# A change to a kernel

A Trainium2 kernel in raw Bass. Each change is traced through the code before it is run; then its result is given, and at the end why.

## The inputs

From the reference program:

~~~python
D_MODEL = 1024
BATCH = 1
SEQ = 2048
DEPTH = 1
N_MIXERS = 4
BLOCK = 128
EPS = 1e-6
SB_HEADS = 16
SB_HEAD_DIM = D_MODEL // SB_HEADS
SB_WIDTH = SB_HEADS * SB_HEAD_DIM
GM_WIDTH = 2 * D_MODEL
GM_CHUNK = 128
GM_GROUPS = 16
CV_WIDTH = 2 * D_MODEL
CV_KERNEL = 31
FX_HEADS = 16
FX_HEAD_DIM = D_MODEL // FX_HEADS
FX_WIDTH = FX_HEADS * FX_HEAD_DIM
kernel_name = "hybrid_sb_gmlp_conv_fox_trunk"
_drawn_inputs = setup_inputs
def setup_inputs(seed: int = 0) -> dict:
    key = jax.random.key(seed)
    ks = iter(jax.random.split(key, 32))
    nA, nB, nC, nD = _layer_counts()
    f32 = jnp.float32
    def nrm(shape, scale):
        return jax.random.normal(next(ks), shape, f32) * scale
    def gain(n, width):
        return 1.0 + nrm((n, width), 0.02)
    d_in = D_MODEL ** -0.5
    return {
        "x": nrm((BATCH, SEQ, D_MODEL), 1.0),
        "a_norm": gain(nA, D_MODEL),
        "a_w_in": nrm((nA, D_MODEL, 4 * SB_WIDTH), d_in),
        "a_w_out": nrm((nA, SB_WIDTH, D_MODEL), SB_WIDTH ** -0.5),
        "b_norm": gain(nB, D_MODEL),
        "b_w_in": nrm((nB, D_MODEL, 3 * GM_WIDTH), d_in),
        "b_v_ln_g": gain(nB, GM_WIDTH),
        "b_v_ln_b": nrm((nB, GM_WIDTH), 0.02),
        "b_w_s": nrm((nB, GM_GROUPS, GM_CHUNK, GM_CHUNK), GM_CHUNK ** -0.5),
        "b_b_s": 1.0 + nrm((nB, GM_GROUPS, GM_CHUNK), 0.1),
        "b_w_out": nrm((nB, GM_WIDTH, D_MODEL), GM_WIDTH ** -0.5),
        "c_norm": gain(nC, D_MODEL),
        "c_w_in": nrm((nC, D_MODEL, 3 * CV_WIDTH), d_in),
        "c_conv_w": nrm((nC, CV_KERNEL, CV_WIDTH), CV_KERNEL ** -0.5),
        "c_conv_b": nrm((nC, CV_WIDTH), 0.02),
        "c_ln_g": gain(nC, CV_WIDTH),
        "c_ln_b": nrm((nC, CV_WIDTH), 0.02),
        "c_w_out": nrm((nC, CV_WIDTH, D_MODEL), CV_WIDTH ** -0.5),
        "d_norm": gain(nD, D_MODEL),
        "d_w_in": nrm((nD, D_MODEL, 4 * FX_WIDTH + FX_HEADS), d_in),
        "d_b_f": 3.0 + nrm((nD, FX_HEADS), 0.5),
        "d_w_out": nrm((nD, FX_WIDTH, D_MODEL), FX_WIDTH ** -0.5),
        "final_norm": 1.0 + nrm((D_MODEL,), 0.02),
    }
def setup_inputs(seed=0):
    import zlib
    import numpy as np
    out = dict(_drawn_inputs(seed))
    spreads = {}
    factors = {'a_norm': 4.658, 'final_norm': 2.825}
    for name, (base, spread) in spreads.items():
        noise = np.random.default_rng([zlib.crc32(name.encode()), seed]).standard_normal(out[name].shape)
        drawn = base * np.exp(spread * noise) if base else spread * noise
        out[name] = __import__('jax').numpy.asarray(drawn.astype(out[name].dtype))
    for name, factor in factors.items():
        out[name] = (out[name] * factor).astype(out[name].dtype)
    return out
~~~

## The kernel

This version passes the check below. Parts that the changes do not touch are left out, as marked.

~~~python
import concourse.bass as bass
from concourse import mybir
from contextlib import ExitStack
F32 = mybir.dt.float32
F32R = mybir.dt.float32r
BF16 = mybir.dt.bfloat16
ALU = mybir.AluOpType
ACT = mybir.ActivationFunctionType
P = 128
S = 2048
D = 1024
H = 16
DH = D // H
KT = D // P
NB = S // P
CH = 512
NC = S // CH
CB = CH // P
EPS = 1e-6
Z_SCALE = DH ** -0.5
HD = D // 2
HH = H // 2
GB = 2
GT = GB * P
SCRATCH = 1024
KB = 1024
AT_IDENT = SCRATCH + 128
AT_HT_HI = AT_IDENT + 512
AT_HT_LO = AT_HT_HI + 64 * KB
BASE = AT_HT_LO + 64 * KB
AT_W = [(BASE + 8 * KB * b, BASE + 8 * KB * b + 4 * KB) for b in range(2)]
AT_Y = BASE + 16 * KB
AT_Q = [BASE + 86 * KB, BASE + 92 * KB]
AT_U = BASE + 32 * KB
AT_RT = BASE + 56 * KB
AT_DV = BASE + 72 * KB
AT_PAIR = BASE + 80 * KB
AT_OST = BASE + 82 * KB
AT_MADE = [BASE + at * KB for at in (84, 85, 91)]
AT_MASK = BASE + 88 * KB
AT_VT = BASE + 90 * KB
AT_SMALL = AT_VT + 512
AT_WV = [(BASE, BASE + 16 * KB), (BASE + 32 * KB, BASE + 48 * KB)]
AT_XT = [BASE + 64 * KB, BASE + 68 * KB, BASE + 72 * KB]
AT_XROW = [BASE + 76 * KB, BASE + 84 * KB]
AT_VST = BASE + 80 * KB
AT_JUNK = BASE + 92 * KB
AT_VFIRST = AT_U + 16 * KB
AT_WSTAGE = [(BASE + a * KB, BASE + b * KB) for a, b in ((16, 24), (20, 28), (84, 76))]
RW = len(AT_WSTAGE)
AT_WO_HI = AT_HT_HI
AT_WO_LO = AT_HT_LO
AT_SLOT = [(AT_HT_HI + 32 * KB, AT_HT_HI + 40 * KB, AT_HT_LO + 32 * KB),
           (AT_HT_HI + 48 * KB, AT_HT_HI + 56 * KB, AT_HT_LO + 48 * KB)]
AT_SLOT += [(BASE + at * KB, BASE + (at + 8) * KB, BASE + (at + 16) * KB) for at in (0, 24, 48)]
AT_XAGAIN = [AT_HT_LO + 40 * KB, AT_HT_LO + 44 * KB, BASE + 72 * KB, BASE + 76 * KB]
AT_NORM_ROW = AT_HT_LO + 56 * KB
AT_JUNK2 = AT_HT_LO + 60 * KB
AT_STAT2 = AT_HT_LO + 62 * KB
def place(nc, name, shape, dt, offset):
    return nc.alloc_sbuf_tensor_at(name, shape, dt, offset=offset)
def as_f32(ap):
    return ap.bitcast(F32)
QPM = 3 * KT
LAST_G = KT - 2
def column_tiles():
    tiles = []
    for i in range(KT):
        tiles += [("k", i), ("q", i)]
        if i >= 2:
            tiles.append(("g", i - 2))
    return tiles + [("g", i) for i in range(LAST_G, KT)]
# ... lines 73 to 83 left out
    first, last = number["g", LAST_G], number["g", KT - 1]
    order += [(first, 2), (first, 0), (last, 2), (last, 0), (first, 1), (last, 1), (first, 3), (last, 3)]
    return [(t, 2 * c + f) for t, c in order for f in range(2)]
TILES = column_tiles()
GROUPS = projection_groups()
NT = len(TILES)
NG = len(GROUPS)
GROUP_OF = {(TILES[t][0], TILES[t][1], c // 2): g for g, (t, c) in enumerate(GROUPS)}
FIRST_G = [min(g for g, (t, _) in enumerate(GROUPS) if t == n) for n in range(NT)]
FINAL_G = [max(g for g, (t, _) in enumerate(GROUPS) if t == n) for n in range(NT)]
def high_stores(g, parity):
    return sum(16 for n in range(parity, g + 1, 2) if TILES[GROUPS[n][0]][0] != "g")
def low_stores(g, parity):
    return 16 * len(range(parity, g + 1, 2))
def column_tile_index(tile):
    kind, pair = tile
    return {"q": 0, "k": KT, "g": 2 * KT}[kind] + pair
STEPS = [(h, c, j, r) for h in range(H) for c in range(NC) for j in range(c, NC) for r in range(CB)]
HS = len(STEPS) // H
NS = len(STEPS)
PAIR = 2
NU = NS // CB
LEAD = 2
RU, RO = 3, 1
HALF = P // 2
GW = CH // 2
LEAD_SCORES = LEAD * CB
TURN_AFTER = 4
WARM = 9
BEFORE = 10
def groups_of_slots():
    slots, g, s = {}, BEFORE, -LEAD
    while g < NG:
        two = s < 0 or s % (HS // CB) == 0 or s % (4 * HS // CB) == 2 * HS // CB + 4
        slots[s] = list(range(g, min(g + (2 if two else 1), NG)))
        g, s = g + len(slots[s]), s + 1
    return slots
SLOT_GROUPS = groups_of_slots()
DONE = [-LEAD_SCORES - 1] * BEFORE + [CB * n + CB - 1 for n in sorted(SLOT_GROUPS) for _ in SLOT_GROUPS[n]]
LOAD_W = {DONE[FINAL_G[t - 2]] + 1: t for t in range(2, NT)}
HI_W = {n + 9: t for n, t in LOAD_W.items()}
PARTS = 4
WO_FROM = [DONE[GROUP_OF["g", KT - 1, c]] + 1 for c in range(2)]
WO_AT = {WO_FROM[k // (KT // 2)] + k % (KT // 2): k for k in range(KT)}
WO_HIGH_AT = {n + 6: k for n, k in WO_AT.items()}
def each_head(offsets):
    return {max(HS * h + at, -LEAD_SCORES): (h, j) for h in range(H) for j, at in enumerate(offsets) if h or j > 1}
PAIR_LOAD = each_head((-36, -24, -14, -2))
PAIR_DIF = each_head((-32, -20, -12, 0))
PAIR_HI = each_head((-28, -18, -6, 2))
PAIR_LO = each_head((-26, -16, -4, 4))
TG = S // GT
OUTM = GB * 2 * QPM
RG = len(AT_SLOT)
RX = len(AT_XAGAIN)
SHORT_FROM = DONE[GROUP_OF["g", KT - 1, 2]] + 1
LAST_K_FROM = NS - HS + 4 * CB + 3
REST_FROM = DONE[NG - 1] + 1
PIECE = 2
PIECES = KT // PIECE
PIECE_STEP = [SHORT_FROM + 8, SHORT_FROM + 11, SHORT_FROM + 14, LAST_K_FROM + 4] + [REST_FROM + at for at in (6, 7, 8, 10)]
LAST_PIECE_STEP = PIECE_STEP[-1] + 8
SUM_AT = {n: i for i, n in enumerate(PIECE_STEP)}
GATE_AT = {n + 4: i for i, n in enumerate(PIECE_STEP)}
HIGH_AT = {n + 8: i for i, n in enumerate(PIECE_STEP)}
OUT_SLOT = NU - 2
LAST_SLOT = LAST_PIECE_STEP // CB
def score_cols(m):
    _, c, j, r = STEPS[m]
    return r * P if j == c else 0
def sigma_block(m):
    _, c, j, r = STEPS[m]
    return CB - 1 - r if j == c else r
def turn_width(m):
    _, c, j, _ = STEPS[m]
    return (sigma_block(m) + 1) * P if j == c else CH
def chunk_end(u):
    h, c, j, _ = STEPS[CB * u]
    return NC * h + c if j == NC - 1 else None
def blocks_before(m):
    return turn_width(m - 1) // P if m % PAIR else 0
def blocks_of_pair(p):
    return (turn_width(PAIR * p) + turn_width(PAIR * p + 1)) // P
def inside(u):
    return 0 <= u < NU
CHAIN = 5
def rms_chain(nc, dve, chain, count, mean_sq, root, recip, tmp):
    def link(ins):
        nonlocal count
        ins.then_inc(chain, 1)
        count = count + 1
        dve.wait_ge(chain, count)
    link(nc.vector.reciprocal(recip, root))
    link(nc.vector.tensor_tensor(tmp, recip, recip, ALU.mult))
    link(nc.vector.tensor_tensor(tmp, tmp, mean_sq, ALU.mult))
    link(nc.vector.tensor_scalar(tmp, tmp, -0.5, 1.5, ALU.mult, ALU.add))
    link(nc.vector.tensor_tensor(recip, recip, tmp, ALU.mult))
    return count
def all_stages(nc, x, xT, a_norm, w_v, w_qkg, w_out, wo_low_parts, v_dram, qk_hi, qk_lo, g_dram, o_hi, o_lo,
                         final_norm, out):
    with ExitStack() as ctx:
        def sem(name):
            return ctx.enter_context(nc.semaphore(name))
        def sems(name, count):
            return [sem(f"{name}{n}") for n in range(count)]
# ... lines 189 to 215 left out
        u_t = [[place(nc, f"u{n}_{r}", [P, CH], F32, AT_U + 2 * KB * (CB * n + r)) for r in range(CB)] for n in range(RU)]
# ... lines 217 to 237 left out
        def pb(name):
            return ctx.enter_context(nc.psum_tensor(name, [P, CH], F32))
        z_ps = [pb(f"z_ps{n}") for n in range(3)]
        turn_ps = [ctx.enter_context(nc.psum_tensor(f"turn_ps{n}", [P, 2, CH], F32)) for n in range(2)]
        t_ps = [turn_ps[n // 2][:, n % 2, :] for n in range(4)]
        o_ps = pb("o_ps")
        p_ps = z_ps[1:]
# ... lines 245 to 288 left out
        s_q = sems("q_chunk_loaded", 2)
        s_const = sem("constants_ready")
        s_z = sem("scores_ready")
        s_u = sem("u_ready")
# ... lines 293 to 335 left out
        LAST = NB - 1
        LAST_PARTS = [slice(0, CH), slice(CH, CH + CH // 2), slice(CH + CH // 2, D)]
        def block_of(s):
            return s // CB, slice((s % CB) * P, (s % CB + 1) * P)
        def piece_ks(i):
            k = i % PIECES * PIECE
            return slice(k, k + PIECE)
        def y_banks(n):
            return y_ps[max(n - 1, 0) % len(y_ps)]
        last_banks = y_banks(LAST) + [y_banks(LAST - 3)[0]]
        def half(f):
            return slice(f * KT // 2, (f + 1) * KT // 2)
        def quarter(q):
            return slice(2 * q, 2 * q + 2)
        def loads_of_xT(n):
            return n // 3 + (1 if n % 3 == 2 else 0)
        def v_stored(eng, v):
            eng.wait_ge(s_vout[v % 2], sum(32 if n % NB else 16 for n in range(v % 2, v + 1, 2)))
        def turned(p):
            return turn_ps[p % 2][:, :, 0:blocks_of_pair(p) * HALF].rearrange("p half (t n) -> p half t n", n=HALF)
        def by_halves(tile, p):
            return tile[:, 0:blocks_of_pair(p) * P].rearrange("p (t half n) -> p half t n", half=2, n=HALF)
        def made_hi(g):
            return made[2 * g % 3]
        def made_lo(g):
            return made[(2 * g + 1) % 3]
        def highs_stored(eng, g):
            for parity in range(2):
                if high_stores(g, parity):
                    eng.wait_ge(s_ghi[parity], high_stores(g, parity))
        def lows_stored(eng, g):
            for parity in range(2):
                eng.wait_ge(s_gst[parity], low_stores(g, parity))
        def bank_of(g):
            if g < BEFORE:
                return p_ps[g % 2]
            return p_ps[SLOT_GROUPS[DONE[g] // CB].index(g)]
        def dv_free(eng, h, j):
            if h and j < NC - 1:
                eng.wait_ge(s_dvused, (NC - 1) * (h - 1) + j + 1)
            if h and j == NC - 1:
                eng.wait_ge(s_o, NC * h)
        with nc.Block() as block:
            @block.sync
            def _(sp):
                def load_x(s):
                    if s >= 2:
                        sp.wait_ge(s_sumsq, s - 1)
                    sp.dma_start(xrow[s % 2][:], x[s * P:(s + 1) * P, :]).then_inc(s_x[s % 2], 16)
                def load_xT(n):
                    if n >= 3:
                        sp.wait_ge(s_hlo, n - 2)
                    sp.dma_start(xt[n % 3][:], xT[n % NB]).then_inc(s_xT[n % 3], 16)
                def load_first(b, q):
                    sp.dma_start(xt[b][:, quarter(q), :], xT[b][:, quarter(q), :]).then_inc(s_xTq[b][q], 16)
                def load_wv_first(k):
                    sp.dma_start(wv_raw[0][:, k, :], w_v[0, :, k, :]).then_inc(s_wvraw[0][k], 16)
                def load_wv_second(q):
                    sp.dma_start(wv_raw[1][:, quarter(q), :], w_v[1, :, quarter(q), :]).then_inc(s_wvraw[1][q], 16)
                def load_pair(h, j):
                    d = NC * h + j
                    if d:
                        sp.wait_ge(s_dlo, d)
                    blocks = slice(j * CB, (j + 1) * CB)
                    sp.dma_start(va[:], v_dram[h, 0:P, blocks, :]).then_inc(s_va, 16)
                    sp.dma_start(vb[:], v_dram[h, 1:P + 1, blocks, :]).then_inc(s_va, 16)
                def load_w(t):
                    if t >= 2:
                        sp.wait_ge(s_p, FINAL_G[t - 2] + 1)
                    sp.dma_start(w_raw[t % 2][:], w_qkg[column_tile_index(TILES[t])]).then_inc(s_wraw[t % 2], 16)
                def load_out_weight(k):
                    if k == 0:
                        sp.wait_ge(s_sumsq, NB)
                    if k >= RW:
                        sp.wait_ge(s_wost[k % RW], 16 * (k // RW))
                    sp.dma_start(stage_raw[k % RW][:], w_out[k * P:(k + 1) * P, :]).then_inc(s_woraw[k % RW], 16)
                def store_out_weight(k):
                    rows = slice(k * P, (k + 1) * P)
                    sp.wait_ge(s_wolo, k + 1)
                    sp.dma_start(wo_low_parts[rows, :], as_f32(stage_lo[k % RW][:])).then_inc(s_wost[k % RW], 16)
                def out_weights_stored(k):
                    for n in range(RW):
                        sp.wait_ge(s_wost[n], 16 * len(range(n, k + 1, RW)))
                def load_k(h, j):
                    highs_stored(sp, GROUP_OF["k", h // 2, j])
                    lows_stored(sp, GROUP_OF["k", h // 2, j])
                    if h:
                        sp.wait_ge(s_z, STEPS.index((h - 1, j, j, CB - 1)) + 1)
                    rows, cols = slice(D + h * DH, D + (h + 1) * DH), slice(j * CH, (j + 1) * CH)
                    for tile, src in ((k_hi, qk_hi), (k_lo, qk_lo)):
                        sp.dma_start(as_f32(tile[0:HALF, cols]), src[rows, cols]).then_inc(s_k[j], 16)
                        sp.dma_start(as_f32(tile[HALF:P, cols]), src[rows, cols]).then_inc(s_k[j], 16)
                def load_q(h, c):
                    highs_stored(sp, GROUP_OF["q", h // 2, c])
                    lows_stored(sp, GROUP_OF["q", h // 2, c])
                    before = (h, c - 2) if c >= 2 else (h - 1, c + 2)
                    if before[0] >= 0:
                        sp.wait_ge(s_z, STEPS.index((*before, NC - 1, CB - 1)) + 1)
                    rows, cols = slice(h * DH, (h + 1) * DH), slice(c * CH, (c + 1) * CH)
                    for tile, src in ((q_hi, qk_hi), (q_lo, qk_lo)):
                        blocks = src[rows, cols].rearrange("p (i two t) -> p two i t", two=PAIR, t=P)
                        for odd in range(PAIR):
                            here = as_f32(tile[c % 2][odd * HALF:(odd + 1) * HALF, :]).rearrange("p (i t) -> p i t", t=P)
                            sp.dma_start(here, blocks[:, odd]).then_inc(s_q[c % 2], 16)
                def chunk_stored(c):
                    sp.wait_ge(s_oout[c % RO], 32 * ((NC * (H - 1) + c) // RO + 1))
                def load_group(t, k, loaded):
                    rows, cols = slice(k.start * P, k.stop * P), slice(t * GT, (t + 1) * GT)
                    for tile, src in ((oa, o_hi), (ob, o_lo), (gt, g_dram)):
                        sp.dma_start(tile[t % RG][:, k, :], src[rows, cols].rearrange("(k p) t -> p k t", p=P)).then_inc(loaded, 16)
                def load_xy(b):
                    if b >= RX:
                        sp.wait_ge(s_stored[b % RX], 16 * (b // RX))
                    sp.dma_start(xy[b % RX][:], x[b * P:(b + 1) * P, :]).then_inc(s_xy[b % RX], 16)
                load_wv_first(0)
                sp.dma_start(norm_col[:], a_norm).then_inc(s_norm, 16)
# ... lines 452 to 497 left out
                for n in range(-LEAD_SCORES, NS):
# ... lines 499 to 523 left out
                    if n in WO_AT:
# ... lines 525 to 527 left out
                        rows = slice(k * P, (k + 1) * P)
                        sp.dma_start(wo_raw[:, k, :], w_out[rows, :]).then_inc(s_woagain[k], 16)
                        sp.dma_start(as_f32(wo_lo[:, k, :]), wo_low_parts[rows, :]).then_inc(s_wolow, 16)
                    if n == SHORT_FROM:
                        sp.wait_ge(s_p, GROUP_OF["g", KT - 1, 2] + 1)
# ... lines 533 to 546 left out
                    if n == NS - 2:
                        sp.wait_ge(s_z, NS)
                        lows_stored(sp, NG - 1)
                        chunk_stored(1)
                        load_group(2, slice(0, KT), s_in[2])
                    if n == NS - 1:
                        sp.wait_ge(s_t, NS // PAIR)
                        load_group(3, slice(0, KT), s_in[3])
                sp.wait_ge(s_o, H * NC)
# ... lines 556 to 573 left out
            def _(pool):
# ... lines 575 to 582 left out
                def weight_normed(t, ks):
                    if ks.start == 0:
                        pool.wait_ge(s_wraw[t % 2], 16 * (t // 2 + 1))
                    for k in ks:
                        last = nc.gpsimd.tensor_scalar(w_raw[t % 2][:, k, :], w_raw[t % 2][:, k, :], norm_col[:, k:k + 1], None, ALU.mult)
                    if ks.stop == KT:
                        last.then_inc(s_wnormed, 1)
                def weight_lo(t, ks):
                    if ks.start == 0:
                        pool.wait_ge(s_whi, t + 1)
                    for k in ks:
                        last = nc.gpsimd.tensor_tensor(w_lo[t % 2][:, k, :], w_raw[t % 2][:, k, :],
                                                       as_f32(w_hi[t % 2][:, k, :]), ALU.subtract)
                    if ks.stop == KT:
                        last.then_inc(s_wlo, 1)
                def dif(h, j):
                    d = NC * h + j
                    pool.wait_ge(s_va, 32 * (d + 1))
                    nc.gpsimd.tensor_tensor(va[:], vb[:], va[:], ALU.subtract).then_inc(s_dif, 1)
                def dv_low(h, j):
                    d = NC * h + j
                    pool.wait_ge(s_dhi, d + 1)
                    blocks = slice(j * CB, (j + 1) * CB)
                    nc.gpsimd.tensor_tensor(dv_head[:, blocks, DH:P], va[:], as_f32(dv_head[:, blocks, 0:DH]),
                                            ALU.subtract).then_inc(s_dlo, 1)
# ... lines 608 to 627 left out
            def _(pe):
                def turn_scale(s):
                    c, tok = block_of(s)
                    pe.wait_ge(s_chain, CHAIN * (s + 1))
                    nc.tensor.transpose(row_ps[c][:, tok], scale[:, s:s + 1].to_broadcast([P, P]), ident[:]).then_inc(s_row, 1)
                def products(v, ks):
                    f, (c, tok) = v // NB, block_of(v % NB)
                    for k in ks:
                        for n, (a, b) in enumerate(((hT_hi, wv_hi[f]), (hT_hi, wv_lo[f]), (hT_lo, wv_hi[f]))):
                            last = nc.tensor.matmul(v_ps[v % len(v_ps)][:], a[:, c, k, tok], b[:, k, :],
                                                    start=(k == 0 and n == 0), stop=(k == KT - 1 and n == 2))
                    return last
# ... lines 640 to 642 left out
                for q in range(KT // 2):
                    for v in range(2):
# ... lines 645 to 652 left out
                        if q == KT // 2 - 1:
                            last.then_inc(s_v, 1)
                for v in range(2, 2 * NB):
                    if v == 2:
# ... lines 657 to 669 left out
                def project(g):
                    t, c = GROUPS[g]
                    cols = slice(c % 2 * GW, (c % 2 + 1) * GW)
                    if g == FIRST_G[t]:
                        pe.wait_ge(s_wlo, t + 1)
                    if t < 2:
                        pe.wait_ge(s_hlo, NB + (c // 2 + 1) * CB)
                    for n in range(QPM):
                        k, (a, b) = n // 3, ((w_hi, hT_hi), (w_hi, hT_lo), (w_lo, hT_hi))[n % 3]
                        last = nc.tensor.matmul(bank_of(g)[:, 0:GW], a[t % 2][:, k, :], b[:, c // 2, k, cols],
                                                start=(n == 0), stop=(n == QPM - 1))
                    last.then_inc(s_p, 1)
                def scores(m, banks):
                    _, c, j, r = STEPS[m]
                    tau = slice(r // PAIR * P, (r // PAIR + 1) * P)
                    for n, (a, b) in enumerate(((q_hi, k_hi), (q_lo, k_hi), (q_hi, k_lo))):
                        for odd in range(PAIR):
                            rows = slice(odd * HALF, (odd + 1) * HALF)
                            lo = score_cols(m + odd)
                            sig = slice(j * CH + lo, (j + 1) * CH)
                            last = nc.tensor.matmul(banks[odd][:, 0:CH - lo], a[c % 2][rows, tau], b[rows, sig],
                                                    start=(n == 0), stop=(n == 2))
                            if n == 2:
                                last.then_inc(s_z, 1)
                def scores_first(u):
                    h, c, j, _ = STEPS[CB * u]
                    if c == 0:
                        pe.wait_ge(s_k[j], 64 * (h + 1))
                    if j == c:
                        pe.wait_ge(s_q[c % 2], 64 * (2 * h + c // 2 + 1))
                    if u:
                        pe.wait_ge(s_u, CB * u)
                    pe.wait_ge(s_plo, SLOT_GROUPS[u - LEAD - 1][0] + 1 if u else BEFORE - 1)
                    scores(CB * u, z_ps[0:2])
                def scores_second(u):
                    pe.wait_ge(s_u, CB * u + 1)
                    pe.wait_ge(s_plo, SLOT_GROUPS[u - LEAD - 1][-1] + 1 if u else BEFORE)
                    scores(CB * u + PAIR, (z_ps[2], z_ps[0]))
                def turns(p):
                    for m in range(PAIR * p, PAIR * p + PAIR):
                        _, c, j, _ = STEPS[m]
                        r = sigma_block(m)
                        for t in range(turn_width(m) // P):
                            lo = t * P if j == c else 0
                            at = (blocks_before(m) + t) * HALF
                            for half in range(2):
                                rows = slice(half * HALF, (half + 1) * HALF)
                                last = nc.tensor.transpose(turn_ps[p % 2][:, half, at:at + HALF],
                                                           u_t[m // CB % RU][t][rows, r * P - lo:(r + 1) * P - lo], ident[rows, rows])
                    last.then_inc(s_t, 1)
                def weigh(m):
                    h, c, j, r = STEPS[m]
# ... lines 722 to 734 left out
                    if end:
                        last.then_inc(s_o, 1)
                    elif j == c and r == CB - 1:
                        last.then_inc(s_dvused, 1)
                def put_out(start, stop):
                    for i in range(start, stop):
                        t, half, m = i // OUTM, i // QPM, i % QPM
                        n, f, k = half // 2, half % 2, m // 3
                        if i == 0:
                            pe.wait_ge(s_woparts, KT)
                            pe.wait_ge(s_wolow, 16 * KT)
                            pe.wait_ge(s_plo, NG)
                            pe.wait_ge(s_u, NS)
                        if half == 0 and m % (3 * PIECE) == 0:
                            pe.wait_ge(s_plow, k // PIECE + 1)
                        if i == OUTM:
                            pe.wait_ge(s_plow, 2 * PIECES)
                        if t >= 2 and i % OUTM == 0:
                            pe.wait_ge(s_mlo, t - 1)
                        if m == 0 and n == 1:
                            pe.wait_ge(s_res, f + 1)
                        if m == 0 and n == len(y_ps):
                            pe.wait_ge(s_ost, H * NC)
                        if m == 0 and n >= len(y_ps) + 1:
                            pe.wait_ge(s_res, 2 * (n - len(y_ps)) + f + 1)
                        a, b = ((m_hi, wo_hi), (m_hi, wo_lo), (m_lo, wo_hi))[m % 3]
                        tok = slice(n % GB * P, (n % GB + 1) * P)
                        last = nc.tensor.matmul(y_banks(n)[f][:], a[t % RG][:, k, tok], b[:, k, f * CH:(f + 1) * CH],
                                                start=(m == 0), stop=(m == QPM - 1))
                        if m == QPM - 1:
                            last.then_inc(s_y, 1)
                for g in range(BEFORE):
                    if g < 2:
                        pe.wait_ge(s_vst, 2 * NB)
                    else:
                        pe.wait_ge(s_plo, g - 1)
                    project(g)
                pe.wait_ge(s_vfirst, 16)
                for k in range(KT):
                    last = nc.tensor.transpose(t_ps[3][:, k * NB:(k + 1) * NB], v_first[:, k * P:(k + 1) * P], ident[0:NB, 0:NB])
                last.then_inc(s_vturned, 1)
                for s in range(-LEAD, NU):
                    if inside(s + LEAD):
                        scores_first(s + LEAD)
                    if s == 0:
                        pe.wait_ge(s_vT, 1)
                    if inside(s):
                        pe.wait_ge(s_r, CB * s + CB)
                        turns(2 * s)
                        turns(2 * s + 1)
                    if inside(s + LEAD):
                        scores_second(s + LEAD)
                    for n, g in enumerate(SLOT_GROUPS.get(s, [])):
                        if inside(s + LEAD):
                            pe.wait_ge(s_u, CB * (s + LEAD) + 2 + n)
                        project(g)
                    if s >= OUT_SLOT:
                        put_out((s - OUT_SLOT) * QPM, (s - OUT_SLOT + 1) * QPM)
                    if inside(s):
                        for m in range(CB * s, CB * s + CB):
                            weigh(m)
                put_out((NU - OUT_SLOT) * QPM, TG * OUTM - QPM)
                pe.wait_ge(s_res, 2 * (LAST - 3) + 2)
                for cols, bank in zip(LAST_PARTS[1:], last_banks[1:]):
                    for k in range(KT):
                        for n, (a, b) in enumerate(((m_hi, wo_hi), (m_hi, wo_lo), (m_lo, wo_hi))):
                            last = nc.tensor.matmul(bank[:, 0:cols.stop - cols.start],
                                                    a[(TG - 1) % RG][:, k, (GB - 1) * P:GB * P], b[:, k, cols],
                                                    start=(k == 0 and n == 0), stop=(k == KT - 1 and n == 2))
                    last.then_inc(s_y, 1)
            @block.scalar
            def _(act):
                def square(s):
                    act.wait_ge(s_x[s % 2], 16 * (s // 2 + 1))
                    if s:
                        act.wait_ge(s_sumsq, s)
                    nc.scalar.activation(junk[:], xrow[s % 2][:], ACT.Square, accum_out=stat[:, s, 0:1]).then_inc(s_sumsq, 1)
                def root(s):
                    act.wait_ge(s_mean, s + 1)
                    nc.scalar.activation(stat[:, s, 2:3], stat[:, s, 1:2], ACT.Sqrt).then_inc(s_root, 1)
                def h_hi(n):
                    c, tok = block_of(n % NB)
                    if n < NB:
                        act.wait_ge(s_xT[n % 3], 16 * loads_of_xT(n))
                    else:
                        act.wait_ge(s_scaled, n - NB + 1)
                        act.wait_ge(s_v, n + 1)
                    nc.scalar.activation(hT_hi[:, c, :, tok], xt[n % 3][:], ACT.Copy).then_inc(s_hhi, 1)
                def first_hi(b, q):
                    c, tok = block_of(b)
                    act.wait_ge(s_xTq[b][q], 16)
                    nc.scalar.activation(hT_hi[:, c, quarter(q), tok], xt[b][:, quarter(q), :],
                                         ACT.Copy).then_inc(s_hhi if q == KT // 2 - 1 else s_qhi, 1)
                def third_hi(f):
                    c, tok = block_of(2)
                    act.wait_ge(s_xThalf if f == 0 else s_xT[2], 16)
                    nc.scalar.activation(hT_hi[:, c, half(f), tok], xt[2][:, half(f), :],
                                         ACT.Copy).then_inc(s_halfhi if f == 0 else s_hhi, 1)
                def wv_high(f, k):
                    act.wait_ge(s_wvraw[f][k if f == 0 else k // 2], 16)
                    nc.scalar.activation(wv_hi[f][:, k, :], wv_raw[f][:, k, :], ACT.Copy, scale=norm_col[:, k:k + 1]).then_inc(s_wvhi, 1)
                def empty_v(v):
# ... lines 837 to 844 left out
                    rows = vst[v % 2][:].rearrange("p (h n) -> p h n", h=HH)
                    act.dma_start(v_dram[heads, 0:P, t, :].rearrange("h p n -> p h n"), rows).then_inc(s_vout[v % 2], 16)
                    if t:
                        act.dma_start(v_dram[heads, P:P + 1, t - 1, :].rearrange("h p n -> p h n"), rows[0:1]).then_inc(s_vout[v % 2], 16)
                def dv_hi(h, j):
                    d = NC * h + j
                    act.wait_ge(s_dif, d + 1)
                    dv_free(act, h, j)
                    nc.scalar.activation(dv_head[:, j * CB:(j + 1) * CB, 0:DH], va[:], ACT.Copy).then_inc(s_dhi, 1)
                def weight_hi(t):
                    act.wait_ge(s_wnormed, t + 1)
                    nc.scalar.activation(w_hi[t % 2][:], w_raw[t % 2][:], ACT.Copy).then_inc(s_whi, 1)
                def made_high(g):
                    kind = TILES[GROUPS[g][0]][0]
                    act.wait_ge(s_p, g + 1)
                    if g >= 2:
                        highs_stored(act, g - 2)
                        lows_stored(act, g - 2)
                    if kind == "g":
                        nc.scalar.activation(as_f32(made_hi(g)[:]), bank_of(g)[:, 0:GW], ACT.Sigmoid).then_inc(s_phi, 1)
                    else:
                        nc.scalar.activation(made_hi(g)[:], bank_of(g)[:, 0:GW], ACT.Copy).then_inc(s_phi, 1)
                def made_place(g):
                    t, c = GROUPS[g]
                    kind, pair = TILES[t]
                    row = pair * P + (D if kind == "k" else 0)
                    return kind, slice(row, row + P), slice(c * GW, (c + 1) * GW)
                def store_high(g):
                    kind, rows, cols = made_place(g)
                    if kind != "g":
                        act.wait_ge(s_phi, g + 1)
                        act.dma_start(qk_hi[rows, cols], as_f32(made_hi(g)[:])).then_inc(s_ghi[g % 2], 16)
                def store_low(g):
                    kind, rows, cols = made_place(g)
                    act.wait_ge(s_plo, g + 1)
                    act.dma_start((g_dram if kind == "g" else qk_lo)[rows, cols], as_f32(made_lo(g)[:])).then_inc(s_gst[g % 2], 16)
                def out_weight_hi(k):
                    act.wait_ge(s_woraw[k % RW], 16 * (k // RW + 1))
                    nc.scalar.activation(stage_hi[k % RW][:], stage_raw[k % RW][:], ACT.Copy).then_inc(s_wohi, 1)
                def out_weight_high(k):
                    act.wait_ge(s_woagain[k], 16)
                    nc.scalar.activation(wo_hi[:, k, :], wo_raw[:, k, :], ACT.Copy).then_inc(s_woparts, 1)
                def stick(m):
                    w = CH - score_cols(m)
                    r = m % CB
                    act.wait_ge(s_z, m + 1)
                    nc.scalar.activation(u_t[(m // CB) % RU][r][:, 0:w], z_ps[r % 3][:, 0:w],
                                         ACT.Sigmoid, scale=-Z_SCALE).then_inc(s_u, 1)
                def hi(p):
                    act.wait_ge(s_t, p + 1)
                    nc.scalar.activation(by_halves(rt_hi[p % 2][:], p), turned(p), ACT.Copy).then_inc(s_hi, 1)
                def empty(e):
                    act.wait_ge(s_o, e + 1)
                    if e >= RO:
                        act.wait_ge(s_oout[e % RO], 32 * (e // RO))
                    nc.scalar.activation(o_st[e % RO][:], o_ps[:], ACT.Copy).then_inc(s_ost, 1)
                def store_o(e):
                    h, c = e // NC, e % NC
                    rows, cols = slice(h * DH, (h + 1) * DH), slice(c * CH, (c + 1) * CH)
                    act.wait_ge(s_ost, e + 1)
                    act.dma_start(o_hi[rows, cols], o_st[e % RO][0:DH, :]).then_inc(s_oout[e % RO], 16)
                    act.dma_start(o_lo[rows, cols], o_st[e % RO][DH:P, :]).then_inc(s_oout[e % RO], 16)
                def piece_start(i):
                    t, k = i // PIECES, piece_ks(i)
                    act.wait_ge(s_psum, i + 1)
                    for j in range(k.start, k.stop):
                        for b in range(GB):
                            part = oa[t][:, j, b * P:(b + 1) * P]
                            first = t * GB + b
                            last = nc.scalar.activation(part, part, ACT.Identity, bias=vT[:, j, first:first + 1])
                    last.then_inc(s_pstart, 1)
                def piece_high(i):
                    t, k = i // PIECES, piece_ks(i)
                    act.wait_ge(s_pgated, i + 1)
                    nc.scalar.activation(m_hi[t][:, k, :], oa[t][:, k, :], ACT.Copy).then_inc(s_phigh, 1)
                def gated_high(t):
                    act.wait_ge(s_gated, t - 1)
                    nc.scalar.activation(m_hi[t % RG][:], oa[t % RG][:], ACT.Copy).then_inc(s_mhi, 1)
                def y_root(n):
                    act.wait_ge(s_ymean, n + 1)
                    nc.scalar.activation(stat2[:, n % RX, 2:3], stat2[:, n % RX, 1:2], ACT.Sqrt).then_inc(s_yroot, 1)
                def finish(n):
                    act.wait_ge(s_res, 2 * n + 2)
                    if n:
                        act.wait_ge(s_ysq, n)
                    nc.scalar.activation(junk2[:], xy[n % RX][:], ACT.Square, accum_out=stat2[:, n % RX, 0:1]).then_inc(s_ysq, 1)
                    y_root(n)
                    act.wait_ge(s_out, n + 1)
                    act.dma_start(out[n * P:(n + 1) * P, :], xy[n % RX][:]).then_inc(s_stored[n % RX], 16)
                def finish_last():
                    for f, cols in enumerate(LAST_PARTS):
                        act.wait_ge(s_res, 2 * LAST + f + 1)
                        act.wait_ge(s_ysq, LAST + f)
                        nc.scalar.activation(junk2[:, cols], xy[LAST % RX][:, cols], ACT.Square, scale=D ** -0.5,
                                             accum_out=last_sums[:, f:f + 1]).then_inc(s_ysq, 1)
                    y_root(LAST)
                    act.wait_ge(s_out, LAST + 1)
                    act.dma_start(out[LAST * P:(LAST + 1) * P, 0:CH], xy[(LAST + 1) % RX][:, 0:CH]).then_inc(s_stored[LAST % RX], 16)
# ... lines 943 to 1024 left out
            def _(dve):
                def mean(s):
                    dve.wait_ge(s_sumsq, s + 1)
                    nc.vector.tensor_scalar(stat[:, s, 1:2], stat[:, s, 0:1], 1.0 / D, EPS, ALU.mult, ALU.add).then_inc(s_mean, 1)
                def chain(s):
                    dve.wait_ge(s_root, s + 1)
                    rms_chain(nc, dve, s_chain, CHAIN * s, stat[:, s, 1:2], stat[:, s, 2:3], scale[:, s:s + 1], stat[:, s, 3:4])
                def scaled(s):
                    n = NB + s
                    c, tok = block_of(s)
                    dve.wait_ge(s_xT[n % 3], 16 * loads_of_xT(n))
                    dve.wait_ge(s_row, s + 1)
                    row = row_ps[c][:, tok].unsqueeze(1).to_broadcast([P, KT, P])
                    nc.vector.tensor_tensor(xt[n % 3][:], xt[n % 3][:], row, ALU.mult).then_inc(s_scaled, 1)
                def h_lo(n):
                    c, tok = block_of(n % NB)
                    dve.wait_ge(s_hhi, n + 1)
                    nc.vector.tensor_tensor(hT_lo[:, c, :, tok], xt[n % 3][:], as_f32(hT_hi[:, c, :, tok]),
                                            ALU.subtract).then_inc(s_hlo, 1)
                def first_lo(b, q):
                    c, tok = block_of(b)
                    last = q == KT // 2 - 1
                    dve.wait_ge(s_hhi if last else s_qhi, b + 1 if last else 2 * q + b + 1)
                    nc.vector.tensor_tensor(hT_lo[:, c, quarter(q), tok], xt[b][:, quarter(q), :],
                                            as_f32(hT_hi[:, c, quarter(q), tok]), ALU.subtract).then_inc(s_hlo if last else s_qlo, 1)
                def third_lo(f):
                    c, tok = block_of(2)
                    dve.wait_ge(s_halfhi if f == 0 else s_hhi, 1 if f == 0 else 3)
                    nc.vector.tensor_tensor(hT_lo[:, c, half(f), tok], xt[2][:, half(f), :], as_f32(hT_hi[:, c, half(f), tok]),
                                            ALU.subtract).then_inc(s_halflo if f == 0 else s_hlo, 1)
                def wv_low(f, k):
                    dve.wait_ge(s_wvhi, KT * f + k + 1)
                    nc.vector.scalar_tensor_tensor(wv_lo[f][:, k, :], wv_raw[f][:, k, :], norm_col[:, k:k + 1],
                                                   as_f32(wv_hi[f][:, k, :]), ALU.mult, ALU.subtract).then_inc(s_wvlo, 1)
                def out_weight_lo(k):
                    dve.wait_ge(s_wohi, k + 1)
                    nc.vector.tensor_tensor(stage_lo[k % RW][:], stage_raw[k % RW][:], as_f32(stage_hi[k % RW][:]),
                                            ALU.subtract).then_inc(s_wolo, 1)
                def made_low(g):
                    kind = TILES[GROUPS[g][0]][0]
                    dve.wait_ge(s_phi, g + 1)
                    if g:
                        highs_stored(dve, g - 1)
                    if kind == "g":
                        nc.vector.tensor_tensor(as_f32(made_lo(g)[:]), bank_of(g)[:, 0:GW], as_f32(made_hi(g)[:]), ALU.mult).then_inc(s_plo, 1)
                    else:
                        nc.vector.tensor_tensor(made_lo(g)[:], bank_of(g)[:, 0:GW], as_f32(made_hi(g)[:]), ALU.subtract).then_inc(s_plo, 1)
                def scan(m):
                    _, c, j, r = STEPS[m]
                    u = u_t[(m // CB) % RU][r][:, 0:CH - score_cols(m)]
                    start, other, op = 1.0, unbroken[:, 0:CH - score_cols(m)], ALU.max
                    if j != c:
                        other, op = u, ALU.min
                        w = CH - score_cols(m - CB)
                        start = u_t[(m // CB - 1) % RU][r][:, w - 1:w]
                        dve.wait_ge(s_r, m - CB + 1)
                    dve.wait_ge(s_u, m + 1)
                    nc.vector.tensor_tensor_scan(u, u, other, start, ALU.mult, op).then_inc(s_r, 1)
                def lo(p):
                    dve.wait_ge(s_hi, p + 1)
                    nc.vector.tensor_tensor(by_halves(rt_lo[p % 2][:], p), turned(p),
                                            by_halves(as_f32(rt_hi[p % 2][:]), p), ALU.subtract).then_inc(s_lo, 1)
                def piece_sum(i):
                    t, k = i // PIECES, piece_ks(i)
                    dve.wait_ge(s_in[t], 48)
                    if i == PIECES - 1:
                        dve.wait_ge(s_first, 48)
                    nc.vector.tensor_tensor(oa[t][:, k, :], oa[t][:, k, :], ob[t][:, k, :], ALU.add).then_inc(s_psum, 1)
                def piece_gate(i):
                    t, k = i // PIECES, piece_ks(i)
                    dve.wait_ge(s_pstart, i + 1)
                    nc.vector.tensor_tensor(oa[t][:, k, :], oa[t][:, k, :], gt[t][:, k, :], ALU.mult).then_inc(s_pgated, 1)
                def piece_low(i):
                    t, k = i // PIECES, piece_ks(i)
                    dve.wait_ge(s_phigh, i + 1)
                    nc.vector.tensor_tensor(m_lo[t][:, k, :], oa[t][:, k, :], as_f32(m_hi[t][:, k, :]), ALU.subtract).then_inc(s_plow, 1)
                def group_start(t):
                    dve.wait_ge(s_in[t % RG], 48 * (t // RG + 1))
                    nc.vector.tensor_tensor(oa[t % RG][:], oa[t % RG][:], ob[t % RG][:], ALU.add).then_inc(s_sum, 1)
                    dve.wait_ge(s_sum, t - 1)
                    blocks = oa[t % RG][:].rearrange("p k (b t) -> p k b t", t=P)
                    start_v = vT[:, :, t * GB:(t + 1) * GB].unsqueeze(3).to_broadcast([P, KT, GB, P])
                    nc.vector.tensor_tensor(blocks, blocks, start_v, ALU.add).then_inc(s_start, 1)
                def gated(t):
                    dve.wait_ge(s_start, t - 1)
                    nc.vector.tensor_tensor(oa[t % RG][:], oa[t % RG][:], gt[t % RG][:], ALU.mult).then_inc(s_gated, 1)
                def gated_low(t):
                    dve.wait_ge(s_mhi, t - 1)
                    nc.vector.tensor_tensor(m_lo[t % RG][:], oa[t % RG][:], as_f32(m_hi[t % RG][:]), ALU.subtract).then_inc(s_mlo, 1)
                def residual(n, f):
                    if f == 0:
                        dve.wait_ge(s_xy[n % RX], 16 * (n // RX + 1))
                    dve.wait_ge(s_y, 2 * n + f + 1)
                    cols = slice(f * CH, (f + 1) * CH)
                    nc.vector.tensor_tensor(xy[n % RX][:, cols], y_banks(n)[f][:], xy[n % RX][:, cols], ALU.add).then_inc(s_res, 1)
                def norm_block(n):
                    st = stat2[:, n % RX]
                    dve.wait_ge(s_ysq, n + 1)
                    nc.vector.tensor_scalar(st[:, 1:2], st[:, 0:1], 1.0 / D, EPS, ALU.mult, ALU.add).then_inc(s_ymean, 1)
                    dve.wait_ge(s_yroot, n + 1)
                    rms_chain(nc, dve, s_ychain, CHAIN * n, st[:, 1:2], st[:, 2:3], st[:, 3:4], st[:, 0:1])
                    nc.vector.scalar_tensor_tensor(xy[n % RX][:], xy[n % RX][:], st[:, 3:4], norm_row[:], ALU.mult, ALU.mult).then_inc(s_out, 1)
# ... lines 1127 to 1220 left out
def stick_breaking_layer(nc, x, xT, a_norm, w_v, w_qkg, w_out, final_norm, out):
    def scratch(name, shape, dt):
        return nc.dram_tensor(name, shape, dt, kind="Internal").ap()
    v_dram = scratch("v_rows", [H, P + 1, NB, DH], F32)
    qk_hi = scratch("qk_hi_cols", [2 * D, S], F32)
    qk_lo = scratch("qk_lo_cols", [2 * D, S], F32)
    g_dram = scratch("gate_cols", [D, S], F32)
    o_hi = scratch("o_hi_cols", [D, S], F32)
    o_lo = scratch("o_lo_cols", [D, S], F32)
    wo_low_parts = scratch("w_out_lo_rows", [D, D], F32)
    all_stages(nc, x, xT, a_norm, w_v, w_qkg, w_out, wo_low_parts, v_dram, qk_hi, qk_lo, g_dram, o_hi, o_lo, final_norm, out)
def kernel(**inputs):
# ... lines 1233 to 1249 left out
    args = [nc.dram_tensor(name, a.shape, mybir.dt.from_np(a.dtype), kind="ExternalInput").ap() for name, a in arrays.items()]
    out = nc.dram_tensor("out", (S, D), F32, kind="ExternalOutput").ap()
# ... lines 1252 to 1255 left out
~~~

## The check

Each version is built for the chip and then run in the instruction-level simulator with its race detector on. The run must end, and the outputs must be finite and agree with the reference within bounds. A version can fail by a data race, a semaphore race, a deadlock, NaN or inf, wrong values, a read of memory that it has not written, or a refusal by the build. The simulator fills memory that was never written with NaN and refuses most reads of bytes that still belong to an earlier tile.

## Change 1, to the kernel above

~~~diff
--- before.py
+++ after.py
@@ -366,10 +366,20 @@
         def lows_stored(eng, g):
             for parity in range(2):
                 eng.wait_ge(s_gst[parity], low_stores(g, parity))
+        def diagonal(u):
+            return STEPS[CB * u][1] == STEPS[CB * u][2]
+        def score_bank(m):
+            bank, lo = m % CB % 3, 0
+            if diagonal(m // CB) and m % CB == CB - 1:
+                bank, lo = 1, CH - P
+            return z_ps[bank][:, lo:lo + CH - score_cols(m)]
         def bank_of(g):
             if g < BEFORE:
                 return p_ps[g % 2]
-            return p_ps[SLOT_GROUPS[DONE[g] // CB].index(g)]
+            s = DONE[g] // CB
+            if g != SLOT_GROUPS[s][0]:
+                return z_ps[2]
+            return z_ps[0 if inside(s + LEAD) and diagonal(s + LEAD) else 1]
         def dv_free(eng, h, j):
             if h and j < NC - 1:
                 eng.wait_ge(s_dvused, (NC - 1) * (h - 1) + j + 1)
@@ -433,10 +443,10 @@
                         sp.wait_ge(s_z, STEPS.index((*before, NC - 1, CB - 1)) + 1)
                     rows, cols = slice(h * DH, (h + 1) * DH), slice(c * CH, (c + 1) * CH)
                     for tile, src in ((q_hi, qk_hi), (q_lo, qk_lo)):
-                        blocks = src[rows, cols].rearrange("p (i two t) -> p two i t", two=PAIR, t=P)
-                        for odd in range(PAIR):
-                            here = as_f32(tile[c % 2][odd * HALF:(odd + 1) * HALF, :]).rearrange("p (i t) -> p i t", t=P)
-                            sp.dma_start(here, blocks[:, odd]).then_inc(s_q[c % 2], 16)
+                        blocks = src[rows, cols].rearrange("p (r t) -> p r t", t=P)
+                        for low, rs in enumerate((slice(0, CB, 3), slice(1, 3))):
+                            here = as_f32(tile[c % 2][low * HALF:(low + 1) * HALF, :]).rearrange("p (i t) -> p i t", t=P)
+                            sp.dma_start(here, blocks[:, rs]).then_inc(s_q[c % 2], 16)
                 def chunk_stored(c):
                     sp.wait_ge(s_oout[c % RO], 32 * ((NC * (H - 1) + c) // RO + 1))
                 def load_group(t, k, loaded):
@@ -679,16 +689,18 @@
                         last = nc.tensor.matmul(bank_of(g)[:, 0:GW], a[t % 2][:, k, :], b[:, c // 2, k, cols],
                                                 start=(n == 0), stop=(n == QPM - 1))
                     last.then_inc(s_p, 1)
-                def scores(m, banks):
+                def scores(m):
                     _, c, j, r = STEPS[m]
                     tau = slice(r // PAIR * P, (r // PAIR + 1) * P)
+                    steps = (m + 1, m) if diagonal(m // CB) and r == 0 else (m, m + 1)
                     for n, (a, b) in enumerate(((q_hi, k_hi), (q_lo, k_hi), (q_hi, k_lo))):
-                        for odd in range(PAIR):
-                            rows = slice(odd * HALF, (odd + 1) * HALF)
-                            lo = score_cols(m + odd)
-                            sig = slice(j * CH + lo, (j + 1) * CH)
-                            last = nc.tensor.matmul(banks[odd][:, 0:CH - lo], a[c % 2][rows, tau], b[rows, sig],
-                                                    start=(n == 0), stop=(n == 2))
+                        for step in steps:
+                            if diagonal(m // CB) and n == 0 and step % CB == CB - 1:
+                                pe.wait_ge(s_z, CB * (m // CB) + 1)
+                            low = step % CB in (1, 2)
+                            rows = slice(low * HALF, (low + 1) * HALF)
+                            sig = slice(j * CH + score_cols(step), (j + 1) * CH)
+                            last = nc.tensor.matmul(score_bank(step), a[c % 2][rows, tau], b[rows, sig], start=(n == 0), stop=(n == 2))
                             if n == 2:
                                 last.then_inc(s_z, 1)
                 def scores_first(u):
@@ -700,11 +712,12 @@
                     if u:
                         pe.wait_ge(s_u, CB * u)
                     pe.wait_ge(s_plo, SLOT_GROUPS[u - LEAD - 1][0] + 1 if u else BEFORE - 1)
-                    scores(CB * u, z_ps[0:2])
+                    scores(CB * u)
                 def scores_second(u):
-                    pe.wait_ge(s_u, CB * u + 1)
+                    if not diagonal(u):
+                        pe.wait_ge(s_u, CB * u + 1)
                     pe.wait_ge(s_plo, SLOT_GROUPS[u - LEAD - 1][-1] + 1 if u else BEFORE)
-                    scores(CB * u + PAIR, (z_ps[2], z_ps[0]))
+                    scores(CB * u + PAIR)
                 def turns(p):
                     for m in range(PAIR * p, PAIR * p + PAIR):
                         _, c, j, _ = STEPS[m]
@@ -776,17 +789,19 @@
                 for s in range(-LEAD, NU):
                     if inside(s + LEAD):
                         scores_first(s + LEAD)
+                        if diagonal(s + LEAD):
+                            scores_second(s + LEAD)
                     if s == 0:
                         pe.wait_ge(s_vT, 1)
                     if inside(s):
                         pe.wait_ge(s_r, CB * s + CB)
                         turns(2 * s)
                         turns(2 * s + 1)
-                    if inside(s + LEAD):
+                    if inside(s + LEAD) and not diagonal(s + LEAD):
                         scores_second(s + LEAD)
                     for n, g in enumerate(SLOT_GROUPS.get(s, [])):
                         if inside(s + LEAD):
-                            pe.wait_ge(s_u, CB * (s + LEAD) + 2 + n)
+                            pe.wait_ge(s_u, CB * (s + LEAD) + (3 if n else 1 if diagonal(s + LEAD) else 2))
                         project(g)
                     if s >= OUT_SLOT:
                         put_out((s - OUT_SLOT) * QPM, (s - OUT_SLOT + 1) * QPM)
@@ -887,8 +902,8 @@
                 def stick(m):
                     w = CH - score_cols(m)
                     r = m % CB
-                    act.wait_ge(s_z, m + 1)
-                    nc.scalar.activation(u_t[(m // CB) % RU][r][:, 0:w], z_ps[r % 3][:, 0:w],
+                    act.wait_ge(s_z, m + 2 if diagonal(m // CB) and r == 0 else m + 1)
+                    nc.scalar.activation(u_t[(m // CB) % RU][r][:, 0:w], score_bank(m),
                                          ACT.Sigmoid, scale=-Z_SCALE).then_inc(s_u, 1)
                 def hi(p):
                     act.wait_ge(s_t, p + 1)
~~~

### Trace

1. The hunks in diff order.
- `diagonal`, `score_bank`: step to PSUM slice of `z_ps`. `bank_of`: first group of a slot in bank 0 or 1, second in bank 2.
- `load_q`: row blocks 0, 3 to partitions 0:64 and 1, 2 to 64:128 of `q_hi`/`q_lo`.
- `scores`: operand halves, step order, banks, and a new PE wait on `s_z`.
- `scores_second`: the `s_u` wait is dropped on diagonal slots.
- Main PE loop: diagonal `scores_second` moves ahead of the `s_r` wait and the turns; project waits become +1, +2 or +3.
- `stick`: wait count for r = 0 and the source slice.

2. Does the new q layout agree with its reads? `src[rows, cols]` viewed as r, t has four blocks. `slice(0, CB, 3)` gives 0 and 3 at positions 0 and 1; `slice(1, 3)` gives 1 and 2. The matmul takes `low = step % CB in (1, 2)` and `tau` from `r // PAIR` of the first step: r = 0 reads partitions 0:64, position 0; r = 1 reads 64:128, position 0; r = 2 reads 64:128, position 1; r = 3 reads 0:64, position 1. All four match. Each `load_q` still issues four DMAs of 16, so `64 * (2 * h + c // 2 + 1)` still counts whole loads. `k_hi` and `k_lo` hold the same rows in both halves.

3. Do widths and banks fit? Diagonal u = 0 has widths 512, 384, 256, 128. `score_bank` gives r = 0 bank 0 [0:512], r = 1 bank 1 [0:384], r = 2 bank 2 [0:256], r = 3 bank 1 [384:512]. No bytes overlap, and each output is inside one bank. Off the diagonal (u = 1) the banks are 0, 1, 2, 0, as before.

4. Does the changed order upset `s_z`? For u = 0, `steps = (1, 0)`: r = 1 increments to 1 and r = 0 to 2; then r = 2 gives 3 and r = 3 gives 4. `stick(0)` waits for `m + 2` = 2, `stick(1)` for 2, `stick(2)` for 3, `stick(3)` for 4. Each wait covers its producer. For u = 159 the values are 637 to 640, and the same offsets hold. `load_k` and `load_q` wait on ends of slots, whose totals are unchanged.

5. Can the groups of r = 1 and r = 3 destroy each other in bank 1? r = 3 starts with `start=True`, which clears the bits of the bank, and it uses the other row tile. `pe.wait_ge(s_z, CB * (m // CB) + 1)` stands before its first matmul; that value arrives with r = 1's last matmul. So r = 1's accumulation is finished and the two row tiles do not write the bank together. That TensorE pair is closed.

6. Are projection banks reused safely? On a diagonal slot the first group takes bank 0 after `s_u` reaches +1, when `stick(0)` has emptied it. Otherwise it takes bank 1 after +2. A second group takes bank 2 after +3. The next `scores_first` waits for all four sticks and for the first group's `s_plo`, freeing banks 0 and 1; `scores_second` waits for the last group's `s_plo`, freeing bank 2. At the end, counting `SLOT_GROUPS` gives 182 groups over slots -2 to 157 (4 before slot 0, then 158 plus 20 doubles); slot 157 has u = 159, which is inside and diagonal, hence bank 0. These reuses close.

7. Who reads bank 1 while r = 3 is written? For u = 0, ACT runs `stick(0)` then `stick(1)`. The second reads `z_ps[1][:, 0:384]` once `s_z` is 2. PE after `scores_first(0)` goes straight into `scores_second(0)`. The line `if not diagonal(u): pe.wait_ge(s_u, CB * u + 1)` drops the `s_u` wait there, and +1 would only have covered `stick(0)` anyway. Its `s_plo` wait concerns earlier projections. Before r = 3 only `s_z >= 1` is awaited, already met. So PE's three writes to bank 1 columns 384:512, on all 128 partitions, are unordered with ACT's read of columns 0:384 of the same bank.

8. Do the disjoint columns save it? The Trainium skill's PSUM page says a TensorE write and a ScalarE read in one bank and quadrant collide even at disjoint columns, and that semaphores must guard by bank. The reverse order does not help: `stick(1)` waits for 2, while r = 3's last write arrives only at 4. Nothing printed makes ACT wait for 4 before `stick(1)`, or PE wait for `s_u` = 2 before r = 3. The same holds at u = 4, 7, 9 and every later diagonal. The passing code kept this apart: r = 3 went to bank 0 after `stick(0)`, which had read bank 0. This is an unordered bank conflict.

9. Does the move ahead of `s_r` expose `u_t`? At s = 2, u = 4 is diagonal. Its sticks reuse `u_t` index 4 % 3 = 1, which held slot 1. Turns of slot 1 were issued earlier on PE. Scans of slot 2 also read slot 1's last columns. Formerly `pe.wait_ge(s_r, CB * s + CB)` preceded `scores_second`, so r = 2 and r = 3 sticks came after those scans. Now, where those sticks overwrite columns that the scans read, that order must come another way, such as through the `s_plo` waits or ACT's loop. DVE's and ACT's main loops are left out, so this stays undecided.

10. Could the early `scores_second` deadlock? It waits for `s_plo` of groups projected in slot s - 1, already issued by PE, and for `s_z` increments of PE's own earlier matmuls. `DONE` puts those groups at the end of slot s - 1. The omitted engine loops hide the exact place, but no printed cycle appears.

11. Layout, counts, widths and projection reuse hold. The fault met first is bank 1 on the first diagonal: PE's r = 3 write and ACT's `stick(1)` read share a bank with no ordering in either direction, on every diagonal slot. The possible `u_t` race is the same kind and ranks below. The remaining doubt is whether the detector judges PSUM by bank or only by bytes. The forecast is a data race in the form of a PSUM bank conflict.

Verdict before the run: it fails with a data race (chance of passing: 32 in 100).

### Result

The version failed with a data race.

~~~text
PsumBankConflict: PSUM bank conflict (core 0): Activation READ(z_ps1) and the earlier PE WRITE(z_ps1) both use PSUM bank 1, partitions 0-31, and nothing orders them: the earlier instruction is PE instruction #1053 and engine Activation is only synchronized with PE instructions through #1047.
Prior Instruction I-3652 :  PE Matmult out=[dt.float32@z_ps1_set+384:[[512, 128], [1, 128]]] in=[dt.float32r@k_lo_twice_84_set+384:[[2048, 64], [1, 128]], dt.float32r@q_hi0_85_set+128:[[256, 64], [1, 128]]] start_tensor_calc=False stop_tensor_calc=True tile_size=(64, 128) tile_position=(0, 0)  update:S[scores_ready]++1
Current Instruction I-18527 : ACT Activation wait:S[scores_ready]>=2 out=[dt.float32@u0_1_91_set:[[512, 128], [1, 384]]] in=[dt.float32@z_ps1_set:[[512, 128], [1, 384]], 0, -0.125, 0] func=ActivationFunctionType.Sigmoid  update:S[u_ready]++1
~~~

## Trying a fix

Step 7 found it: PE #1053 is r = 3's last matmul, and `stick(1)` waits for `scores_ready` 2, covering PE only through #1047; it needs 4. Step 9's `u_t` reuse lost its printed `s_r` order, so the r = 2 and r = 3 sticks get it back.

~~~diff
--- before.py
+++ after.py
@@ -903,5 +903,7 @@
                     w = CH - score_cols(m)
                     r = m % CB
-                    act.wait_ge(s_z, m + 2 if diagonal(m // CB) and r == 0 else m + 1)
+                    if diagonal(m // CB) and m >= CB and r >= PAIR:
+                        act.wait_ge(s_r, m - 2 * CB + 1)
+                    act.wait_ge(s_z, m + (2, 3, 1, 1)[r] if diagonal(m // CB) else m + 1)
                     nc.scalar.activation(u_t[(m // CB) % RU][r][:, 0:w], score_bank(m),
                                          ACT.Sigmoid, scale=-Z_SCALE).then_inc(s_u, 1)
~~~

Diagonal sticks now wait for slot counts 2, 4, 3 and 4, so bank 1 is read only after both its writers. The added `s_r` wait repeats an order the passing version had through PE. The remaining risk is a cycle: at u = 27, `stick(1)` now depends on slot 24's second `s_plo`, whose `made_high` has an unprinted place. An `s_u` wait on PE before the turns would risk one on every diagonal, so this side weighs better. Chance of passing: 72 in 100.

The patched version passed the check.

The run confirms that a wait for 4 orders `stick(1)` behind r = 3, in the simulator; it was not run on a chip. No deadlock came, so the cycle feared at u = 27 is not there; the one feared for an `s_u` wait on PE before the turns was not run and rests on left-out loops. The `s_r` wait, tested by no run alone, adds order of unproven need, since the main loops of ACT and DVE are left out. At u = 7 the scans that it awaits read columns which these sticks overwrite, so the sticks must come later in any case; at u = 9 the scan of slot 7 starts a chunk and reads no earlier slot. Making PE's r = 3 await `s_u` at `CB * u + 2` could also order the bank.

## Why change 1 failed

The deciding rule is the Trainium skill's on PSUM: two engines must be kept apart by bank and quadrant, disjoint columns included. The passing kernel put r = 3 in `z_ps[0]` behind `pe.wait_ge(s_u, CB * u + 1)`.

On a chip an overlap would raise `PSUM_COLLISION` and mostly corrupt the read. Whether the timing overlaps there was not run.

The trace in hindsight. The forecast of the trace was right, and by the real cause; steps 7 and 8 decided it and hold. The message settles step 11's doubt: the detector judges by bank. Step 7's ACT order and steps 9 and 10 rested partly on left-out loops. The patched version keeps the early `scores_second`, so its pass answers step 10's deadlock in the simulator. It does not show whether step 9's `u_t` reuse needed more order, since the patch adds an `s_r` wait there.

To carry over. When a change lets two engines use one PSUM bank in the same quadrant, disjoint columns included, check that waits, direct or through other engines, put one engine's access wholly before the other's; waits that cover only each result's own producer do not order the bank.
